# A change to a kernel

A Trainium2 kernel in raw Bass. Each change is traced through the code before it is run; then its result is given, and at the end why.

## The inputs

From the reference program:

~~~python
D_MODEL = 1024
BATCH = 1
SEQ = 256
DEPTH = 2
D_CONV = D_MODEL // 2
D_POOL = D_MODEL // 2
CONV_K = 31
POOL_WINDOWS = (2, 4, 8, 16)
N_POOL_GROUPS = len(POOL_WINDOWS)
POOL_GROUP = D_POOL // N_POOL_GROUPS
POOL_OUT_GROUP = D_MODEL // N_POOL_GROUPS
N_BRANCHES = 2
D_IN = 2 * D_CONV + D_POOL + N_BRANCHES * D_MODEL
N_EXPERT_GROUPS = 4
EXPERTS_PER_GROUP = 8
N_EXPERTS = N_EXPERT_GROUPS * EXPERTS_PER_GROUP
TOP_K = 2
D_EXPERT = D_MODEL // 4
N_MOD = 6
EPS = 1e-6
HEAD_DIM = 64
DIFF_HEADS = 4
DIFF_VDIM = 2 * HEAD_DIM
SB_HEADS = 8
DIFF_WIDTH = DIFF_HEADS * DIFF_VDIM
SB_WIDTH = SB_HEADS * HEAD_DIM
MIX_WIDTH = DIFF_WIDTH + SB_WIDTH
DIFF_QK = DIFF_HEADS * 2 * HEAD_DIM
SB_QK = SB_HEADS * HEAD_DIM
IN_WIDTH = 2 * DIFF_QK + DIFF_WIDTH + 2 * SB_QK + SB_WIDTH
Q_BLOCK = 128
PEER_HEADS = 8
N_KEYS = 128
N_EXPERTS_2 = N_KEYS * N_KEYS
PEER_TOPK = 16
HALF_Q = 128
QUERY_DIM = 2 * HALF_Q
TOKEN_CHUNK = 128
DEEPNORM_ALPHA = (2.0 * DEPTH) ** 0.25
LN_EPS = 1e-5
def setup_inputs(seed=0):
    out = dict(first_inputs(seed))
    for name, value in second_inputs(seed + 1).items():
        if name != "x":
            out[name + "_2"] = value
    return out
def setup_inputs(seed=0):
    import zlib
    import numpy as np
    out = dict(_drawn_inputs(seed))
    spreads = {}
    factors = {'conv_b': 3.312,
     'conv_ln_g': 2.701,
     'conv_ln_b': 4.582,
     'b_conv_out': 3.813,
     'b_router_group': 4.485,
     'b_router_expert': 4.693,
     'subln_g_2': 5.442}
    for name, (base, spread) in spreads.items():
        noise = np.random.default_rng([zlib.crc32(name.encode()), seed]).standard_normal(out[name].shape)
        drawn = base * np.exp(spread * noise) if base else spread * noise
        out[name] = __import__('jax').numpy.asarray(drawn.astype(out[name].dtype))
    for name, factor in factors.items():
        out[name] = (out[name] * factor).astype(out[name].dtype)
    return out
~~~

## The kernel

This version passes the check below. Parts that the changes do not touch are left out, as marked.

~~~python
import math
from contextlib import ExitStack
import concourse.bass as bass
import numpy as np
from concourse import mybir
F32 = mybir.dt.float32
BF16 = mybir.dt.bfloat16
F32R = mybir.dt.float32r
U32 = mybir.dt.uint32
ALU = mybir.AluOpType
ACT = mybir.ActivationFunctionType
AX = mybir.AxisListType
P = 128
D = 1024
T = 256
L = 2
KC = D // P
TH = T // P
CK = 31
DCONV = 512
CC = DCONV // P
NG, EPG = 4, 8
NE = NG * EPG
NR = NG + NE
EPS1, EPS2 = 1e-6, 1e-5
HD = 64
DH, SH = 4, 8
PH, PTOP, NK = 8, 16, 128
HP = PH * 2
NSEL = PH * PTOP
ALPHA = (2.0 * L) ** 0.25
NEG = -1.0e30
SLOTS = 3
TILE = 2048
HALF = TILE // 2
IN_T, POOL_T, CONV_T, OUT_T = 14, 1, 2, 4
J_IN = 0
J_POOL = J_IN + IN_T
J_CONV = J_POOL + POOL_T
J_OUT = J_CONV + CONV_T
J_MOE = J_OUT + OUT_T
TILES1 = J_MOE + 3 * NE
IN2_T, WO_T, WQ_T, KEY_T, U_T = 12, 4, 8, 1, NK // 2
J_WO = IN2_T
J_WQ = J_WO + WO_T
J_KEY = J_WQ + WQ_T
J_U = J_KEY + KEY_T
J_V = J_U + U_T
TILES2 = J_V + U_T
TILES = L * (TILES1 + TILES2)
HALVES1, HALVES2 = 2 * 3 * NE, 2 * 2 * U_T
C_V = 2 * U_T
ADA_G = 4
ADA_GROUPS = L * 6 * D // 256 // ADA_G
ADA_BUFS = 3
assert TILES1 % SLOTS == 0 and TILES2 % SLOTS == 0
HEAD = 10
G4 = T // 4
LB = 3
UN_POOL, UN_CONV, UN_OUT, UN_ROUT = 14, 18, 22, 26
UNITS1 = 27
UN_WO, UN_WQ, UN_SC, UN_U = 12, 16, 24, 32
# ... lines 63 to 66 left out
def columns(parts):
    at, out = 0, {}
    for name, n in parts:
        out[name] = (at, at + n)
        at += n
    return out, at
# ... lines 73 to 77 left out
COLC, NCOLC = columns([("final_g", KC), ("c", KC)])
def program(nc, w_ada, wstream, x_in, params1, params2, consts, inv_count, out):
    ctx = ExitStack()
    with ctx:
        def sb(name, shape, dt=F32):
            return ctx.enter_context(nc.sbuf_tensor(name, shape, dt))
        def sem(name):
            return ctx.enter_context(nc.semaphore(name))
        slot = [sb(f"slot{i}", [P, TILE]) for i in range(SLOTS)]
        w_hi = [sb(f"w_hi{i}", [P, HALF], F32R) for i in range(2)]
        w_lo = [sb(f"w_lo{i}", [P, HALF], F32R) for i in range(2)]
        arena = sb("arena", [P, NK, T])
# ... lines 90 to 103 left out
        eact = sb("eact", [P, 2, 2, T], F32R)
        lamb = sb("lamb", [P, 16])
        rsm = sb("rsm", [P, 16])
        REGION = nc.sbuf_usable_end // 32 * 32 - 4 * 2 * KC * T
        assert nc.sbuf_base <= REGION
        x_parts = nc.alloc_sbuf_tensor_at("x_parts", [P, 2, KC, T], F32R, offset=REGION)
        HOTS = 3
        hot = nc.alloc_sbuf_tensor_at("hot", [P, HOTS, 2, 4, P], F32, offset=REGION)
        gated_hot = nc.alloc_sbuf_tensor_at("gated_hot", [P, 2, 4, P], F32, offset=REGION + 4 * HOTS * 8 * P)
        x_hi, x_lo = x_parts[:, 0], x_parts[:, 1]
        act_hi = [x_parts[:, 0, b, :] for b in range(2)]
        act_lo = [x_parts[:, 1, b, :] for b in range(2)]
        def par(t, cols, name):
            a, b = cols[name]
            return t[:, a:b]
        def area(at, n):
            return arena[:, at:at + n, :]
        def flat(at, n):
            return arena[:, at:at + n, :].rearrange("p a b -> p (a b)")
        ADA_IN = [flat(32 * b, 32).rearrange("p (j k n) -> p j k n", j=ADA_G, k=KC) for b in range(ADA_BUFS)]
        ADA_SUM = [area(105 + ADA_G * b, ADA_G) for b in range(2)]
        SQ, H = area(0, 8), area(8, 8)
        UA, SG = area(16, 4), area(20, 4)
        GA, GB = area(24, 8), area(32, 8)
        YA, YB, MIX = area(40, 8), area(48, 8), area(56, 8)
        VPAD = flat(64, 5)[:, 0:CC * (T + CK - 1)].rearrange("p (c t) -> p c t", c=CC)
        UP, CV = area(69, 4), area(73, 4)
        PPAD = [flat(77 + 5 * i, 5)[:, 0:CC * (T + 16)].rearrange("p (c t) -> p c t", c=CC) for i in range(4)]
        PLD, INVC, TMP1 = area(97, 4), area(101, 4), area(105, 8)
        MEAN, VAR, RSTD = area(113, 1), area(114, 1), area(115, 1)
        CVN, CVS = area(116, 4), area(120, 4)
        RT = flat(73, 4)
        SGM, EACT, GU = area(77, 2), area(79, 2), area(81, 2)
        DIAG = flat(83, 1).rearrange("p (h t) -> p h t", h=TH)
        CMB = flat(84, 1)[:, 0:TH * NE].rearrange("p (h e) -> p h e", h=TH)
        DQ, DK, SQT, SKT = area(0, 4), area(4, 4), area(8, 4), area(12, 4)
        DV = flat(16, 4).rearrange("p (h n) -> p h n", h=TH)
        SV = flat(20, 4).rearrange("p (h n) -> p h n", h=TH)
        ALIBI = area(24, 8).rearrange("p (h b) t -> p h b t", h=DH)
        SCO = [area(32 + 2 * i, 2) for i in range(2)]
        EXO = [area(36 + 2 * i, 2) for i in range(2)]
        ATT = [area(40 + i, 1) for i in range(2)]
        ATT_T = area(42, 8).rearrange("p (h b) t -> p h b t", h=DH)
        DIFF, DSQ, DRS = area(50, 4), area(54, 4), area(58, 4)
        MIXT = area(62, 8)
        SW = 384
        ZS, NA, L1, LF, WW = (flat(70 + 6 * i, 6).rearrange("p (g t) -> p g t", g=4) for i in range(5))
        MASK = flat(100, 2)[:, 0:SW]
        YC, SQ2, TMP2 = area(0, 8), area(8, 8), area(16, 8)
        MEAN2, VAR2, RSTD2 = area(24, 1), area(25, 1), area(26, 1)
        QT = area(28, 16)
        SC = [flat(112 + 8 * h, 8).rearrange("p (s n) -> p s n", s=HP) for h in range(TH)]
        WORK = flat(64, 8).rearrange("p (s n) -> p s n", s=HP)
        CAND, CWORK = area(72, 8), area(80, 8)
        EQ = area(88, 8).rearrange("p (h j) (k a) -> p h j k a", h=PH, k=16)
        EQS = flat(88, 8).rearrange("p (s a) -> p s a", a=16)
        EQH = flat(88, 8).rearrange("p (h j a) -> p h j a", h=PH, j=16)
        TOPV = flat(96, 1).rearrange("p (s j) -> p s j", s=HP)
        TOPI = flat(97, 1).bitcast(U32).rearrange("p (s j) -> p s j", s=HP)
        TOPF = flat(98, 1).rearrange("p (h q j) -> p h q j", h=PH, q=2)
        BV = flat(99, 1)[:, 0:NSEL].rearrange("p (h j) -> p h j", h=PH)
        BP = flat(100, 1)[:, 0:NSEL].bitcast(U32)
        BPH = BP.rearrange("p (h j) -> p h j", h=PH)
        BA = flat(101, 1)[:, 0:NSEL].bitcast(U32)
        BB = flat(102, 1)[:, 0:NSEL].bitcast(U32)
        BF = flat(103, 1).rearrange("p (q s) -> p q s", q=2)
        BE = flat(104, 1).rearrange("p (t h j) -> p t h j", t=TH, h=PH)
        BS = flat(105, 1)[:, 0:TH * PH].rearrange("p (t h) -> p t h", t=TH)
        picks = flat(106, 3).rearrange("p (q t s) -> p q t s", q=3, t=TH)
        acc = ctx.enter_context(nc.psum_tensor("acc", [P, 4, 512], F32))
        lin = [ctx.enter_context(nc.psum_tensor(f"lin{i}", [P, 512], F32)) for i in range(LB)]
        stat = ctx.enter_context(nc.psum_tensor("stat", [P, 512], F32))
        accT = acc[:, :, :].rearrange("p b (c t) -> p (b c) t", c=2)
        G_PS, U_PS, C_PS = lin[0], lin[1], lin[2]
        w_loaded = [sem(f"w_loaded{i}") for i in range(SLOTS)]
        slot_free = [sem(f"slot_free{i}") for i in range(SLOTS)]
        hi_ready = sem("hi_ready")
        split_ready = sem("split_ready")
        half_done = sem("half_done")
# ... lines 183 to 226 left out
        def _(sp):
            sp.dma_start(cst[:, :], consts[:, :]).then_inc(small_loaded, 16)
            with sp.Fori(0, ADA_GROUPS // ADA_BUFS) as i:
                for b in range(ADA_BUFS):
                    sp.wait_ge(ada_free, i * ADA_BUFS + b + 1)
                    for j in range(ADA_G):
                        sp.dma_start(flat(32 * b + KC * j, KC), w_ada[i * (ADA_BUFS * ADA_G) + (b * ADA_G + j)])\
                          .then_inc(ada_loaded[b], 16)
            with sp.Fori(0, TILES // SLOTS) as i:
                for s in range(SLOTS):
                    sp.wait_ge(slot_free[s], i + 1)
                    sp.dma_start(slot[s][:, :], wstream[i * SLOTS + s]).then_inc(w_loaded[s], 16)
        @block.gpsimd
# ... lines 240 to 283 left out
        def _(pe):
            mm = nc.tensor.matmul
            def loaded(count, j):
                pe.wait_ge(w_loaded[j % SLOTS], (count + j // SLOTS + 1) * 16)
                return slot[j % SLOTS]
            def column_sum(value, src, n):
                pe.wait_ge(stat_in, value)
                for k in range(n):
                    last = mm(stat[:, 0:T], ones[:, :], src[:, k, :], start=(k == 0), stop=(k == n - 1))
                last.then_inc(stat_out, 1)
            def linear(count, j, rhs, unit, base_unit):
                w = loaded(count, j)
                pe.wait_ge(lin_free, base_unit + unit + 1)
                bank = lin[unit % LB]
                wv = w[:, :].rearrange("p (k n) -> p k n", k=KC)
                for n in range(2):
                    for k in range(KC):
                        last = mm(bank[:, n * T:(n + 1) * T], wv[:, k, n * P:(n + 1) * P], rhs[:, k, :],
                                  start=(k == 0), stop=(k == KC - 1))
                last.then_inc(slot_free[j % SLOTS], 1)
            for s in range(SLOTS):
                pe.sem_inc(slot_free[s], 1)
            pe.sem_inc(half_done, 2)
            pe.sem_inc(sums_used, 2)
# ... lines 308 to 311 left out
            def open_acc():
                for b in range(4):
                    mm(acc[:, b, :], zeros[:, :], zeros[:, 0:1].to_broadcast([P, 512]), start=True, stop=False)
            def close_acc(done):
                for b in range(4):
                    last = mm(acc[:, b, :], zeros[:, :], zeros[:, 0:1].to_broadcast([P, 512]), start=False, stop=True)
                last.then_inc(done, 1)
            def products(out, hi, lo, x, start, stop):
                n = len(x)
                for i, (cols_, (xh, xl)) in enumerate(x):
                    mm(out, hi[:, cols_], xh, start=(start and i == 0), stop=False)
                    mm(out, hi[:, cols_], xl, start=False, stop=False)
                    last = mm(out, lo[:, cols_], xh, start=False, stop=(stop and i == n - 1))
                return last
            def half_ready(rings, c, j0, parity):
                j = j0 + c // 2
                if c % 2 == 0:
                    pe.wait_ge(split_ready, parity + c // 2 + 1)
                else:
                    pe.wait_ge(slot_free[j % SLOTS], rings + j // SLOTS + 2)
                return w_hi[c % 2], w_lo[c % 2]
# ... lines 333 to 340 left out
            with pe.Fori(0, L) as l:
# ... lines 342 to 349 left out
                for g in range(CC):
                    pe.wait_ge(lin_free, units + UN_POOL + g + 1)
                    bank = lin[(UN_POOL + g) % LB]
                    for n in range(2):
                        last = mm(bank[:, n * T:(n + 1) * T], w[:, (2 * g + n) * P:(2 * g + n + 1) * P],
                                  PLD[:, g, :], start=True, stop=True)
                    last.then_inc(slot_free[J_POOL % SLOTS] if g == CC - 1 else part_done, 1)
                column_sum(l * 4 + 2, CV, CC)
                column_sum(l * 4 + 3, SQ, CC)
                pe.wait_ge(cvs_ready, l + 1)
                for j in range(CONV_T):
                    w = loaded(rings, J_CONV + j)[:, :].rearrange("p (k n) -> p k n", k=CC)
                    for half in range(2):
                        u = UN_CONV + 2 * j + half
                        pe.wait_ge(lin_free, units + u + 1)
                        for n in range(2):
                            for k in range(CC):
                                m = (2 * half + n) * P
                                last = mm(lin[u % LB][:, n * T:(n + 1) * T], w[:, k, m:m + P], CVS[:, k, :],
                                          start=(k == 0), stop=(k == CC - 1))
                        last.then_inc(slot_free[(J_CONV + j) % SLOTS] if half else part_done, 1)
                pe.wait_ge(mixed_ready, l + 1)
                for j in range(OUT_T):
# ... lines 373 to 381 left out
                last.then_inc(part_done, 1)
                pe.wait_ge(lin_free, units + UNITS1 + LB)
                open_acc()
                parity = l * (HALVES1 // 2)
                e0 = l * NE
                pe.wait_ge(h2_split, l + 1)
                def expert_in(c, i, e, bank, free):
                    pe.wait_ge(free, e + 1)
                    for n in range(2):
                        hi, lo = half_ready(rings + i, c + n, J_MOE, parity + i * 3)
                        x = [(slice(k * P, (k + 1) * P), (x_hi[:, k, :], x_lo[:, k, :])) for k in range(KC)]
                        products(bank[:, n * T:(n + 1) * T], hi, lo, x, True, True).then_inc(half_done, 1)
                def spread_weights(e):
                    pe.wait_ge(diag_ready, e + 1)
                    for th in range(TH):
                        last = mm(C_PS[:, th * P:(th + 1) * P], ones[:, :], DIAG[:, th, :], start=True, stop=True)
                    last.then_inc(up_done, 1)
                def expert_down(c, i, e):
                    pe.wait_ge(eact_ready, e + 2)
                    for half in range(2):
                        hi, lo = half_ready(rings + i, c + half, J_MOE, parity + i * 3)
                        for n in range(4):
                            x = [(slice(k * 512 + n * P, k * 512 + (n + 1) * P), (eact[:, 0, k, :], eact[:, 1, k, :]))
                                 for k in range(2)]
                            last = products(accT[:, 4 * half + n, :], hi, lo, x, False, False)
                        last.then_inc(half_done, 1)
# ... lines 408 to 418 left out
            with pe.Fori(0, L) as l:
# ... lines 420 to 423 left out
                for j in range(IN2_T):
                    if j in (4, 5, 10, 11):
# ... lines 426 to 428 left out
                        for th in range(TH):
                            for k in range(KC):
                                last = mm(lin[j % LB][:, th * T:(th + 1) * T], xT[:, k, th * P:(th + 1) * P],
                                          wv[:, k, :], start=(k == 0), stop=(k == KC - 1))
                        last.then_inc(slot_free[j % SLOTS], 1)
                    else:
                        linear(rings, j, xT, j, units)
                def scores(d):
                    b, h = divmod(d, DH)
                    if d >= 2:
                        pe.wait_ge(smax_ready, l * 8 + d - 1)
                    for m in range(2):
                        r = slice(m * HD, (m + 1) * HD)
                        last = mm(acc[:, 2 * (d % 2) + m, 0:(b + 1) * P], DQ[r, h, b * P:(b + 1) * P],
                                  DK[r, h, 0:(b + 1) * P], start=True, stop=True)
                    last.then_inc(sc_done, 1)
                pe.wait_ge(lin_free, units + IN2_T + LB)
                scores(0)
                scores(1)
# ... lines 448 to 502 left out
                for j in range(WQ_T):
                    linear(rings, J_WQ + j, xT, UN_WQ + j, units)
                pe.wait_ge(lin_free, units + UN_SC + LB)
                pe.wait_ge(x3_split, l + 1)
                w = loaded(rings, J_KEY)[:, :].rearrange("p (s n) -> p s n", s=HP)
                for s in range(8):
                    th, q = divmod(s, 4)
                    pe.wait_ge(lin_free, units + UN_SC + s + 1)
                    for a in range(4):
                        hp = 4 * q + a
                        last = mm(lin[(UN_SC + s) % LB][:, a * P:(a + 1) * P], QT[:, hp, th * P:(th + 1) * P],
                                  w[:, hp, :], start=True, stop=True)
                    last.then_inc(slot_free[J_KEY % SLOTS] if s == 7 else part_done, 1)
                parity = l * (HALVES2 // 2) + L * (HALVES1 // 2)
                x = [(slice(k * P, (k + 1) * P), (x_hi[:, k, :], x_lo[:, k, :])) for k in range(KC)]
                def u_tile(j, i):
                    pe.wait_ge(lin_free, units + i * SLOTS + (UN_U + j + 1))
                    for a in range(2):
                        hi, lo = half_ready(rings + i, 2 * j + a, J_U, parity + i * SLOTS)
                        products(lin[(UN_U + j) % LB][:, a * T:(a + 1) * T], hi, lo, x, True, True)\
                            .then_inc(half_done, 1)
# ... lines 524 to 537 left out
                def gate_group(g, i):
                    n = l * G4 + i * 6 + g
                    pe.wait_ge(scaled_hot, n + 1)
                    for t in range(4):
                        last = mm(acc[:, g % HOTS, t * P:(t + 1) * P], gated_hot[:, g % 2, t, :],
                                  hot[:, g % HOTS, 1, t, :], start=True, stop=True)
                    last.then_inc(g_done, 1)
# ... lines 545 to 551 left out
                def v_tile(j, i):
                    for a in range(2):
                        hi, lo = half_ready(rings + i, 2 * j + a, J_V, parity + i * SLOTS + U_T)
                        for n in range(KC):
                            last = products(accT[:, n, :], hi, lo,
                                            [(slice(n * P, (n + 1) * P), (act_hi[a], act_lo[a]))], False, False)
                        last.then_inc(half_done, 1)
# ... lines 559 to 566 left out
        def _(act):
            A = nc.scalar.activation
            def tile_through(rings, j):
                act.wait_ge(slot_free[j % SLOTS], rings + j // SLOTS + 2)
            def high_part(rings, c, j0, number, arena_col=None):
                j = j0 + c // 2
                act.wait_ge(w_loaded[j % SLOTS], (rings + j // SLOTS + 1) * 16)
                act.wait_ge(half_done, number + c + 1)
                if arena_col is not None:
                    A(act_hi[c % 2].unsqueeze(1), arena[:, bass.ds(arena_col, 1), :], ACT.Copy)
                A(w_hi[c % 2][:, :], slot[j % SLOTS][:, (c % 2) * HALF:(c % 2 + 1) * HALF], ACT.Copy)\
                    .then_inc(hi_ready, 1)
            def halves_done(number):
                act.wait_ge(half_done, number + 2)
            def unit1(l, u):
                part = {14: 1, 15: 2, 16: 3, UN_CONV: 4, UN_CONV + 2: 5, UN_ROUT: 6}
                if u in part:
                    act.wait_ge(part_done, l * PARTS1 + part[u])
                elif u < UN_POOL:
                    tile_through(l * (TILES1 // SLOTS), J_IN + u)
                elif u < UN_CONV:
                    tile_through(l * (TILES1 // SLOTS), J_POOL)
                elif u < UN_OUT:
                    tile_through(l * (TILES1 // SLOTS), J_CONV + (u - UN_CONV) // 2)
                else:
                    tile_through(l * (TILES1 // SLOTS), J_OUT + u - UN_OUT)
                return lin[u % LB]
            def unit2(l, u):
                count = l * (TILES2 // SLOTS) + L * TILES1 // SLOTS
                if UN_SC <= u < UN_SC + 7:
                    act.wait_ge(part_done, l * PARTS2 + (L * PARTS1 + u - UN_SC + 1))
                elif u < UN_WO:
                    tile_through(count, u)
                elif u < UN_WQ:
                    tile_through(count, J_WO + u - UN_WO)
                elif u < UN_SC:
                    tile_through(count, J_WQ + u - UN_WQ)
                else:
                    tile_through(count, J_KEY)
                return lin[u % LB]
            def root(value, src, dst):
                act.wait_ge(var_ready, value)
                A(dst, src, ACT.Sqrt).then_inc(std_ready, 1)
# ... lines 610 to 613 left out
            with act.Fori(0, L) as l:
# ... lines 615 to 648 left out
                root(l * 3 + 3, VAR, RSTD)
                A(RT[:, 0:TH * NR], unit1(l, UN_ROUT)[:, 0:TH * NR], ACT.Copy).then_inc(lin_free, 1)
                rings, number = l * (TILES1 // SLOTS), l * HALVES1
                high_part(rings, 0, J_MOE, number)
                high_part(rings, 1, J_MOE, number)
# ... lines 654 to 656 left out
                A(RT[:, 200:216], RT[:, 200:216], ACT.Exp).then_inc(re_ready, 1)
                def expert_silu(e, halves):
                    halves_done(halves)
                    act.wait_ge(eact_ready, l * NE + e + 1)
                    A(SGM, G_PS[:, :].rearrange("p (c t) -> p c t", c=2), ACT.Silu).then_inc(silu_done, 1)
                high_part(rings, 2, J_MOE, number)
                high_part(rings, 3, J_MOE, number)
                expert_silu(0, number + 2)
                high_part(rings, 4, J_MOE, number)
                with act.Fori(0, NE - 1) as i:
                    high_part(rings + i, 5, J_MOE, number + i * 6)
                    high_part(rings + i, 6, J_MOE, number + i * 6)
                    high_part(rings + i, 7, J_MOE, number + i * 6)
                    expert_silu(i + 1, number + i * 6 + 6)
                    high_part(rings + i, 8, J_MOE, number + i * 6)
                    high_part(rings + i, 9, J_MOE, number + i * 6)
                    high_part(rings + i, 10, J_MOE, number + i * 6)
                high_part(rings, HALVES1 - 1, J_MOE, number)
# ... lines 675 to 679 left out
            with act.Fori(0, L) as l:
# ... lines 681 to 683 left out
                for j in range(IN2_T):
# ... lines 685 to 688 left out
                    else:
                        dst = {0: DQ, 1: DK, 3: SQT, 4: SKT}[which][:, 2 * half:2 * half + 2]
                    A(dst, bank, ACT.Copy).then_inc(lin_free, 1)
                def soft(d):
                    b = d // DH
                    act.wait_ge(smax_ready, l * 8 + d + 1)
                    for m in range(2):
                        last = A(EXO[d % 2][:, m, 0:(b + 1) * P], SCO[d % 2][:, m, 0:(b + 1) * P], ACT.Exp,
                                 bias=rsm[:, 4 * (d % 2) + m:4 * (d % 2) + m + 1],
                                 accum_out=rsm[:, 4 * (d % 2) + 2 + m:4 * (d % 2) + 3 + m])
                    last.then_inc(e_ready, 1)
                def move(d):
                    b, h = divmod(d, DH)
                    act.wait_ge(tr_done, l * 8 + d + 1)
                    A(ATT_T[:, h, 0:b + 1, b * P:(b + 1) * P],
                      lin[d % 2][:, 0:(b + 1) * P].rearrange("p (k q) -> p k q", k=b + 1),
                      ACT.Copy).then_inc(tr_out, 1)
                soft(0)
                for d in range(8):
# ... lines 708 to 710 left out
                act.wait_ge(dpv_done, l + 1)
                A(DIFF, accT[:, 0:4, :], ACT.Copy).then_inc(dpv_out, 1)
                act.wait_ge(dvar_ready, l + 1)
                A(DRS, DRS, ACT.Sqrt).then_inc(dstd_ready, 1)
                for w4 in range(2):
# ... lines 716 to 723 left out
                    A(MIXT[:, 4 + 2 * w4:6 + 2 * w4], stat[:, :].rearrange("p (c t) -> p c t", c=2),
                      ACT.Copy).then_inc(spv_out, 1)
                for j in range(WO_T):
                    A(TMP2[:, 2 * j:2 * j + 2], unit2(l, UN_WO + j)[:, :].rearrange("p (c t) -> p c t", c=2),
                      ACT.Copy).then_inc(lin_free, 1)
                root(L * 3 + 1 + l * 2 + 1, VAR2, RSTD2)
                for j in range(WQ_T):
                    A(QT[:, 2 * j:2 * j + 2], unit2(l, UN_WQ + j)[:, :].rearrange("p (c t) -> p c t", c=2),
                      ACT.Copy).then_inc(lin_free, 1)
                for s in range(8):
                    th, q = divmod(s, 4)
                    A(SC[th][:, 4 * q:4 * q + 4, :],
                      unit2(l, UN_SC + s)[:, :].rearrange("p (a n) -> p a n", a=4),
                      ACT.Copy).then_inc(lin_free, 1)
                rings = l * (TILES2 // SLOTS) + L * TILES1 // SLOTS
                number = l * HALVES2 + L * HALVES1
                def gelu(j, i):
                    halves_done(number + i * 6 + (2 * j + 2))
                    A(arena[:, bass.ds(i * 6 + 2 * j, 2), :],
                      lin[(UN_U + j) % LB][:, :].rearrange("p (c t) -> p c t", c=2), ACT.Gelu).then_inc(lin_free, 1)
                def u_steps(i):
                    for s in range(SLOTS):
                        high_part(rings + i, 2 * s + 1, J_U, number + i * 6)
                        high_part(rings + i, 2 * s + 2, J_U, number + i * 6)
                        gelu(s, i)
                high_part(rings, 0, J_U, number)
# ... lines 750 to 756 left out
                A(picksT[:, 0:2, :], acc[:, 2, :].rearrange("p (q t) -> p q t", q=2), ACT.Copy)
                A(picksT[:, 2, :], acc[:, 3, 0:T], ACT.Copy).then_inc(ptr_out, 1)
                with act.Fori(HEAD, U_T // SLOTS) as i:
                    u_steps(i)
                high_part(rings, 2 * U_T - 1, J_U, number)
                gelu(U_T - 1, 0)
                def scale_group(g, i):
                    n = l * G4 + i * 6 + g
                    act.wait_ge(hot_ready, n + 1)
                    act.wait_ge(g_done, n + 1)
                    for t in range(4):
                        last = A(gated_hot[:, g % 2, t, :], hot[:, g % HOTS, 0, t, :], ACT.Identity,
                                 scale=picksT[:, 2, bass.ds(i * 24 + (4 * g + t), 1)])
                    last.then_inc(scaled_hot, 1)
# ... lines 771 to 776 left out
                with act.Fori(0, U_T // SLOTS) as i:
                    for c in range(2 * SLOTS):
                        high_part(rings + i, c, J_V, number + i * 6 + C_V, i * 6 + c)
                for c in range(U_T // SLOTS * 6, 2 * U_T):
                    high_part(rings, c, J_V, number + C_V, c)
                act.wait_ge(v_done, l + 1)
                A(TMP2, accT, ACT.Copy).then_inc(v_out, 1)
                root(L * 3 + 1 + l * 2 + 2, VAR2, RSTD2)
            act.wait_ge(final_ready, 1)
# ... lines 786 to 788 left out
        def _(dve):
            V = nc.vector
            TT, TS, STT = V.tensor_tensor, V.tensor_scalar, V.scalar_tensor_tensor
            def over(ap, n):
                return ap.to_broadcast([P, n, T])
            def rstd(sum_value, root_value, src_bank, n, eps, var, dst):
                dve.wait_ge(stat_out, sum_value)
                TS(var[:, 0, :], src_bank, 1.0 / n, eps, ALU.mult, ALU.add).then_inc(var_ready, 1)
                dve.wait_ge(std_ready, root_value)
                V.reciprocal(dst[:, 0, :], dst[:, 0, :])
                dve.drain()
            def squares(src, dst):
                TT(dst, src, src, ALU.mult).then_inc(stat_in, 1)
            def modulated(dst, gains, shifts):
                TT(dst, xT[:, :, :], over(RSTD, KC), ALU.mult)
                dve.drain()
                for k in range(KC):
                    if shifts is None:
                        TS(xT[:, k, :], dst[:, k, :], gains[:, k:k + 1], None, ALU.mult)
                    else:
                        TS(dst[:, k, :], dst[:, k, :], gains[:, k:k + 1], shifts[:, k:k + 1], ALU.mult, ALU.add)
            def low_part(c, j, number, arena_col=None):
                dve.wait_ge(hi_ready, number + c + 1)
                if arena_col is not None:
                    TT(act_lo[c % 2].unsqueeze(1), arena[:, bass.ds(arena_col, 1), :], act_hi[c % 2].bitcast(F32).unsqueeze(1),
                       ALU.subtract)
                TT(w_lo[c % 2][:, :], slot[j % SLOTS][:, (c % 2) * HALF:(c % 2 + 1) * HALF], w_hi[c % 2][:, :].bitcast(F32),
                   ALU.subtract).then_inc(slot_free[j % SLOTS] if c % 2 else split_ready, 1)
            dve.sem_inc(eact_ready, 1)
            dve.sem_inc(ada_free, ADA_BUFS)
# ... lines 819 to 841 left out
            with dve.Fori(0, L) as l:
                units = l * UNITS1
                def moved(u):
                    dve.wait_ge(lin_free, units + u + 1 + LB)
                squares(xT[:, :, :], SQ)
                rstd(l * 4 + 1, l * 3 + 1, stat[:, 0:T], D, EPS1, VAR, RSTD)
# ... lines 848 to 918 left out
                def r(a, *shape):
                    n = int(np.prod(shape))
                    v = RT[:, a:a + n]
                    if len(shape) == 2:
                        return v.rearrange("p (h n) -> p h n", h=shape[0])
                    if len(shape) == 3:
                        return v.rearrange("p (h g n) -> p h g n", h=shape[0], g=shape[1])
                    return v
# ... lines 927 to 936 left out
                def wide(ap, n):
                    return ap.unsqueeze(2).to_broadcast([P, TH, n])
# ... lines 939 to 1002 left out
                def diagonal(e):
                    for th in range(TH):
                        last = TS(DIAG[:, th, :], ident[:, :], CMB[:, th, bass.ds(e, 1)], None, ALU.mult)
                    last.then_inc(diag_ready, 1)
                def expert_act(e):
                    dve.wait_ge(silu_done, l * NE + e + 2)
                    dve.wait_ge(up_done, l * NE + e + 1)
                    TT(GU, SGM, U_PS[:, :].rearrange("p (c t) -> p c t", c=2), ALU.mult)
                    dve.drain()
                    TT(GU, GU, C_PS[:, 0:T].unsqueeze(1).to_broadcast([P, 2, T]), ALU.mult)
                    dve.drain()
                    V.tensor_copy(eact[:, 0], GU)
                    dve.drain()
                    TT(eact[:, 1], GU, eact[:, 0].bitcast(F32), ALU.subtract).then_inc(eact_ready, 1)
# ... lines 1017 to 1053 left out
            with dve.Fori(0, L) as l:
# ... lines 1055 to 1057 left out
                def moved2(u):
                    dve.wait_ge(lin_free, units + u + 1 + LB)
# ... lines 1060 to 1071 left out
                def shifted(d):
                    b, h = divmod(d, DH)
                    kv = (b + 1) * P
                    s = SCO[d % 2]
                    dve.wait_ge(sc_done, l * 8 + d + 1)
                    STT(s[:, :, 0:kv], acc[:, 2 * (d % 2):2 * (d % 2) + 2, 0:kv], HD ** -0.5,
                        ALIBI[:, h, b, 0:kv].unsqueeze(1).to_broadcast([P, 2, kv]), ALU.mult, ALU.add)
                    dve.drain()
                    a = 4 * (d % 2)
                    V.tensor_reduce(rsm[:, a:a + 2], s[:, :, 0:kv], AX.X, ALU.max)
                    dve.drain()
                    TS(rsm[:, a:a + 2], rsm[:, a:a + 2], -1.0, None, ALU.mult).then_inc(smax_ready, 1)
# ... lines 1084 to 1201 left out
                HEAD_C = HEAD * 6 - 1
                for c in range(HEAD_C):
                    low_part(c, J_U + c // 2, number)
                    next(work, None)
                    if c == HEAD_C - 12:
                        for _ in work:
                            pass
# ... lines 1209 to 1224 left out
                def hot_rows(g, i):
                    at = bass.ds(i * 24 + 4 * g, 4)
                    TT(hot[:, g % HOTS], iota[:, :].unsqueeze(1).unsqueeze(1).to_broadcast([P, 2, 4, P]),
                       picksT[:, 0:2, at].unsqueeze(3).to_broadcast([P, 2, 4, P]), ALU.is_equal)\
                        .then_inc(hot_ready, 1)
                def apply_gates(g, i):
                    dve.wait_ge(g_done, l * G4 + i * 6 + g + 3)
                    a = arena[:, :, bass.ds(i * 24 + 4 * g, 4)]
                    TT(a, a, acc[:, g % HOTS, :].rearrange("p (t n) -> p n t", t=4), ALU.mult)
                dve.wait_ge(ptr_out, l + 1)
                dve.wait_ge(lin_free, units + UNITS2 + LB)
                V.memset(lamb[:, 8:9], 0.0)
                for g in range(HOTS):
# ... lines 1238 to 1256 left out
            dve.drain().then_inc(final_ready, 1)
def rsm_wide(arena):
    return arena[:, 127, 0:2 * HD]
def kernel(**inputs):
# ... lines 1261 to 1264 left out
    def cols(v):
        return v.reshape(-1, P).T
    def rows(v):
        return np.broadcast_to(v.reshape(1, -1), (P, v.size))
    def k_tiles(w, order=None):
        n = w.shape[1] // 256
        t = w.reshape(-1, P, n, 256).transpose(2, 1, 0, 3).reshape(n, P, -1)
        return t if order is None else t[order]
    stream = np.zeros((TILES, P, TILE), f32)
    at = 0
    def put(t):
        nonlocal at
        stream[at:at + t.shape[0], :, 0:t.shape[2]] = t
        at += t.shape[0]
    def halved(t):
        return t.reshape(-1, P, KC, 2, P).transpose(0, 1, 3, 2, 4).reshape(-1, P, TILE)
# ... lines 1281 to 1328 left out
    for name in arrays:
        arrays[name] = np.ascontiguousarray(arrays[name])
        aps[name] = nc.dram_tensor(name, arrays[name].shape, F32, kind="ExternalInput").ap()
    out = nc.dram_tensor("out", (P, KC, T), F32, kind="ExternalOutput").ap()
# ... lines 1333 to 1336 left out
~~~

## The check

Each version is built for the chip and then run in the instruction-level simulator with its race detector on. The run must end, and the outputs must be finite and agree with the reference within bounds. A version can fail by a data race, a semaphore race, a deadlock, NaN or inf, wrong values, a read of memory that it has not written, or a refusal by the build. The simulator fills memory that was never written with NaN and refuses most reads of bytes that still belong to an earlier tile.

## Change 1, to the kernel above

~~~diff
--- before.py
+++ after.py
@@ -54,7 +54,7 @@
 ADA_GROUPS = L * 6 * D // 256 // ADA_G
 ADA_BUFS = 3
 assert TILES1 % SLOTS == 0 and TILES2 % SLOTS == 0
-HEAD = 10
+HEAD = 13
 G4 = T // 4
 LB = 3
 UN_POOL, UN_CONV, UN_OUT, UN_ROUT = 14, 18, 22, 26
@@ -153,9 +153,9 @@
         MEAN2, VAR2, RSTD2 = area(24, 1), area(25, 1), area(26, 1)
         QT = area(28, 16)
         SC = [flat(112 + 8 * h, 8).rearrange("p (s n) -> p s n", s=HP) for h in range(TH)]
-        WORK = flat(64, 8).rearrange("p (s n) -> p s n", s=HP)
-        CAND, CWORK = area(72, 8), area(80, 8)
-        EQ = area(88, 8).rearrange("p (h j) (k a) -> p h j k a", h=PH, k=16)
+        CAND = area(80, 8)
+        WORK = flat(88, 8).rearrange("p (s n) -> p s n", s=HP)
+        CWORK = area(88, 8)
         EQS = flat(88, 8).rearrange("p (s a) -> p s a", a=16)
         EQH = flat(88, 8).rearrange("p (h j a) -> p h j a", h=PH, j=16)
         TOPV = flat(96, 1).rearrange("p (s j) -> p s j", s=HP)
@@ -179,6 +179,8 @@
         slot_free = [sem(f"slot_free{i}") for i in range(SLOTS)]
         hi_ready = sem("hi_ready")
         split_ready = sem("split_ready")
+        act_lo_ready = sem("act_lo_ready")
+        hi_used = sem("hi_used")
         half_done = sem("half_done")
         ada_loaded = [sem(f"ada_loaded{i}") for i in range(ADA_BUFS)]
         ada_free, part_sums, sums_used = sem("ada_free"), sem("part_sums"), sem("sums_used")
@@ -304,6 +306,7 @@
             for s in range(SLOTS):
                 pe.sem_inc(slot_free[s], 1)
             pe.sem_inc(half_done, 2)
+            pe.sem_inc(hi_used, 2)
             pe.sem_inc(sums_used, 2)
             pe.sem_inc(g_done, 2)
             pe.wait_ge(consts_made, 1)
@@ -316,20 +319,29 @@
                 for b in range(4):
                     last = mm(acc[:, b, :], zeros[:, :], zeros[:, 0:1].to_broadcast([P, 512]), start=False, stop=True)
                 last.then_inc(done, 1)
-            def products(out, hi, lo, x, start, stop):
-                n = len(x)
-                for i, (cols_, (xh, xl)) in enumerate(x):
-                    mm(out, hi[:, cols_], xh, start=(start and i == 0), stop=False)
-                    mm(out, hi[:, cols_], xl, start=False, stop=False)
-                    last = mm(out, lo[:, cols_], xh, start=False, stop=(stop and i == n - 1))
-                return last
-            def half_ready(rings, c, j0, parity):
-                j = j0 + c // 2
+            def half_tile(rings, c, j0, pairs, outs, closed, x_low=None):
+                pe.wait_ge(hi_ready, pairs * 2 + c + 1)
+                hi, lo = w_hi[c % 2], w_lo[c % 2]
+                for out_, terms in outs:
+                    for i, (cols_, x) in enumerate(terms):
+                        mm(out_, hi[:, cols_], x[0], start=(closed and i == 0), stop=False)
+                if x_low is not None:
+                    pe.wait_ge(act_lo_ready, x_low)
+                for out_, terms in outs:
+                    for cols_, x in terms:
+                        last = mm(out_, hi[:, cols_], x[1], start=False, stop=False)
+                last.then_inc(hi_used, 1)
                 if c % 2 == 0:
-                    pe.wait_ge(split_ready, parity + c // 2 + 1)
+                    pe.wait_ge(split_ready, pairs + c // 2 + 1)
                 else:
+                    j = j0 + c // 2
                     pe.wait_ge(slot_free[j % SLOTS], rings + j // SLOTS + 2)
-                return w_hi[c % 2], w_lo[c % 2]
+                for out_, terms in outs:
+                    for i, (cols_, x) in enumerate(terms):
+                        last = mm(out_, lo[:, cols_], x[0], start=False, stop=(closed and i == len(terms) - 1))
+                last.then_inc(half_done, 1)
+            def whole_x(k):
+                return slice(k * P, (k + 1) * P), (x_hi[:, k, :], x_lo[:, k, :])
             with pe.Fori(0, ADA_GROUPS // 2) as i:
                 for b in range(2):
                     pe.wait_ge(part_sums, i * 2 + b + 1)
@@ -382,15 +394,14 @@
                 last.then_inc(part_done, 1)
                 pe.wait_ge(lin_free, units + UNITS1 + LB)
                 open_acc()
-                parity = l * (HALVES1 // 2)
+                pairs = l * (HALVES1 // 2)
                 e0 = l * NE
                 pe.wait_ge(h2_split, l + 1)
                 def expert_in(c, i, e, bank, free):
                     pe.wait_ge(free, e + 1)
                     for n in range(2):
-                        hi, lo = half_ready(rings + i, c + n, J_MOE, parity + i * 3)
-                        x = [(slice(k * P, (k + 1) * P), (x_hi[:, k, :], x_lo[:, k, :])) for k in range(KC)]
-                        products(bank[:, n * T:(n + 1) * T], hi, lo, x, True, True).then_inc(half_done, 1)
+                        half_tile(rings + i, c + n, J_MOE, pairs + i * 3,
+                                  [(bank[:, n * T:(n + 1) * T], [whole_x(k) for k in range(KC)])], True)
                 def spread_weights(e):
                     pe.wait_ge(diag_ready, e + 1)
                     for th in range(TH):
@@ -399,12 +410,10 @@
                 def expert_down(c, i, e):
                     pe.wait_ge(eact_ready, e + 2)
                     for half in range(2):
-                        hi, lo = half_ready(rings + i, c + half, J_MOE, parity + i * 3)
-                        for n in range(4):
-                            x = [(slice(k * 512 + n * P, k * 512 + (n + 1) * P), (eact[:, 0, k, :], eact[:, 1, k, :]))
-                                 for k in range(2)]
-                            last = products(accT[:, 4 * half + n, :], hi, lo, x, False, False)
-                        last.then_inc(half_done, 1)
+                        outs = [(accT[:, 4 * half + n, :],
+                                 [(slice(k * 512 + n * P, k * 512 + (n + 1) * P), (eact[:, 0, k, :], eact[:, 1, k, :]))
+                                  for k in range(2)]) for n in range(4)]
+                        half_tile(rings + i, c + half, J_MOE, pairs + i * 3, outs, False)
                 expert_in(0, 0, e0, G_PS, silu_done)
                 expert_in(2, 0, e0, U_PS, eact_ready)
                 spread_weights(e0)
@@ -513,14 +522,12 @@
                         last = mm(lin[(UN_SC + s) % LB][:, a * P:(a + 1) * P], QT[:, hp, th * P:(th + 1) * P],
                                   w[:, hp, :], start=True, stop=True)
                     last.then_inc(slot_free[J_KEY % SLOTS] if s == 7 else part_done, 1)
-                parity = l * (HALVES2 // 2) + L * (HALVES1 // 2)
-                x = [(slice(k * P, (k + 1) * P), (x_hi[:, k, :], x_lo[:, k, :])) for k in range(KC)]
+                pairs = l * (HALVES2 // 2) + L * (HALVES1 // 2)
                 def u_tile(j, i):
                     pe.wait_ge(lin_free, units + i * SLOTS + (UN_U + j + 1))
                     for a in range(2):
-                        hi, lo = half_ready(rings + i, 2 * j + a, J_U, parity + i * SLOTS)
-                        products(lin[(UN_U + j) % LB][:, a * T:(a + 1) * T], hi, lo, x, True, True)\
-                            .then_inc(half_done, 1)
+                        half_tile(rings + i, 2 * j + a, J_U, pairs + i * SLOTS,
+                                  [(lin[(UN_U + j) % LB][:, a * T:(a + 1) * T], [whole_x(k) for k in range(KC)])], True)
                 with pe.Fori(0, HEAD) as i:
                     for s in range(SLOTS):
                         u_tile(s, i)
@@ -551,11 +558,9 @@
                 open_acc()
                 def v_tile(j, i):
                     for a in range(2):
-                        hi, lo = half_ready(rings + i, 2 * j + a, J_V, parity + i * SLOTS + U_T)
-                        for n in range(KC):
-                            last = products(accT[:, n, :], hi, lo,
-                                            [(slice(n * P, (n + 1) * P), (act_hi[a], act_lo[a]))], False, False)
-                        last.then_inc(half_done, 1)
+                        outs = [(accT[:, n, :], [(slice(n * P, (n + 1) * P), (act_hi[a], act_lo[a]))]) for n in range(KC)]
+                        half_tile(rings + i, 2 * j + a, J_V, pairs + i * SLOTS + U_T, outs, False,
+                                  l * (2 * U_T) + i * (2 * SLOTS) + (2 * j + a + 1))
                 with pe.Fori(0, U_T // SLOTS) as i:
                     for s in range(SLOTS):
                         v_tile(s, i)
@@ -571,11 +576,12 @@
             def high_part(rings, c, j0, number, arena_col=None):
                 j = j0 + c // 2
                 act.wait_ge(w_loaded[j % SLOTS], (rings + j // SLOTS + 1) * 16)
-                act.wait_ge(half_done, number + c + 1)
+                act.wait_ge(hi_used, number + c + 1)
+                last = A(w_hi[c % 2][:, :], slot[j % SLOTS][:, (c % 2) * HALF:(c % 2 + 1) * HALF], ACT.Copy)
                 if arena_col is not None:
-                    A(act_hi[c % 2].unsqueeze(1), arena[:, bass.ds(arena_col, 1), :], ACT.Copy)
-                A(w_hi[c % 2][:, :], slot[j % SLOTS][:, (c % 2) * HALF:(c % 2 + 1) * HALF], ACT.Copy)\
-                    .then_inc(hi_ready, 1)
+                    act.wait_ge(half_done, number + c + 1)
+                    last = A(act_hi[c % 2].unsqueeze(1), arena[:, bass.ds(arena_col, 1), :], ACT.Copy)
+                last.then_inc(hi_ready, 1)
             def halves_done(number):
                 act.wait_ge(half_done, number + 2)
             def unit1(l, u):
@@ -811,7 +817,8 @@
                 dve.wait_ge(hi_ready, number + c + 1)
                 if arena_col is not None:
                     TT(act_lo[c % 2].unsqueeze(1), arena[:, bass.ds(arena_col, 1), :], act_hi[c % 2].bitcast(F32).unsqueeze(1),
-                       ALU.subtract)
+                       ALU.subtract).then_inc(act_lo_ready, 1)
+                dve.wait_ge(half_done, number + c + 1)
                 TT(w_lo[c % 2][:, :], slot[j % SLOTS][:, (c % 2) * HALF:(c % 2 + 1) * HALF], w_hi[c % 2][:, :].bitcast(F32),
                    ALU.subtract).then_inc(slot_free[j % SLOTS] if c % 2 else split_ready, 1)
             dve.sem_inc(eact_ready, 1)
@@ -1204,8 +1211,7 @@
                     low_part(c, J_U + c // 2, number)
                     next(work, None)
                     if c == HEAD_C - 12:
-                        for _ in work:
-                            pass
+                        assert next(work, "done") == "done"
                         dve.drain().then_inc(bl_ready, 1)
                 dve.wait_ge(be_ready, l + 1)
                 V.tensor_reduce(BS, BE, AX.X, ALU.add)
~~~

### Trace

1. The hunks in order.
 - `HEAD` 10 to 13: head loops on PE, ACT and DVE, and `HEAD_C = HEAD * 6 - 1` goes from 59 to 77.
 - `WORK` moves from columns 64-71 to 88-95, `CAND` from 72-79 to 80-87, `CWORK` from 80-87 to 88-95; `EQ` is deleted, `EQS` and `EQH` stay on 88-95.
 - New semaphores `act_lo_ready` and `hi_used`; PE seeds `hi_used` with 2.
 - `products` and `half_ready` give way to `half_tile`, with passes hi·x0, hi·x1, lo·x0.
 - `expert_in`, `expert_down`, `u_tile`, `v_tile` call it; `parity` becomes `pairs`.
 - ACT `high_part` waits on `hi_used` before `w_hi`, and on `half_done` only before `act_hi`.
 - DVE `low_part` increments `act_lo_ready` and waits on `half_done` before `w_lo`.
 - DVE: the loop that drained `work` at c == HEAD_C - 12 becomes an assertion that it is exhausted.

2. Head columns. `gelu` writes `bass.ds(i * 6 + 2 * j, 2)`. With i = 12, j = 2 the columns are 76 and 77, so the head writes 0-77 (formerly 0-59). Do the routing temporaries collide? The new ones start at 80: `CAND` 80-87, `WORK`/`CWORK`/`EQS`/`EQH` 88-95, then `TOPV` 96 up to `picks` 106-108, and `SC` 112-127. Old `WORK` 64-71 and `CAND` 72-79 would have been hit; they moved. The head stays below 80. `QT` at 28-43 is read by PE score matmuls before u_tile on PE, and gelu follows u_tile's `half_done`; that closes it as it did with columns 0-59.

3. What else lives in 60-77 in the second block? `MIXT` 62-69, `ZS` 70-75, `NA` 76-81, `DSQ`/`DRS` 54-61. `MIXT` is consumed by the WO matmuls, which precede `UN_WQ` on PE. WO outputs reach ACT through `unit2`, and every score unit follows. `ZS` and `NA` finish before `MIXT` is complete. All are earlier than the head.

4. `WORK` and `CWORK` now share 88-95, with `EQS`. The users are in left-out lines (top16, routing): top16 of the scores uses `WORK`, `CAND` is built from `TOPV`, top16 of `CAND` uses `CWORK`, then `EQS`/`EQH`. All are DVE work. Does any of it overlap? The names suggest sequential phases on one queue, with drains in lines not printed. VectorE without a wait or an explicit drain can show stale reads, but a later phase that writes these columns is the same pattern as reuse of `EQS`. Deleting `EQ` is safe only if unseen lines do not name it; `EQS`, `EQH` cover the same bytes. The deciding lines are left out. Interleaving two halves through a generator remains sequential if one generator runs after another.

5. Work exhaustion. The assertion `next(work, "done") == "done"` at c = 77 - 12 = 65 follows `next(work, None)` for c = 0..65, which is 66 steps. Formerly c = 47, so 48 steps and a drain loop. The number of yields is in left-out lines; whether it is at most 66 cannot be decided. A failure would be an assertion in the builder. The assertion's text suggests it was counted against 66.

6. Timing of `bl_ready` at c = 65: who waits? ACT after the head loop does left-out work up to `ptr_out`, and `be_ready`, of which DVE waits after the low parts. Head loop on ACT: `u_steps(i)` for i = 0..12 emits high parts 1..78, and gelu 0..38. After it, ACT handles the softmax exp and waits on `bl_ready`. DVE's c runs 0..76, needing `hi_ready` only up to 77 halves. Can ACT finish high part 78 with DVE at most at 76? `high_part` 78 waits `hi_used >= number + 79`; seed 2, so 77 halves used, i.e. halves 0..76. Half 76's hi pass needs only `hi_ready` and its predecessors. But PE half 77's lo pass needs low part 77. `gelu(38)` needs `half_done >= number + 78 + 2`, so halves 0..77 all done, including low part 77. Does that deadlock?

7. Compare the old code: HEAD = 10, HEAD_C = 59, so low parts 0..58 precede `be_ready`; gelu(29), in the head loop, needs half 59 done and low part 59. The same offset existed, so the order of left-out lines decides: lines 1209-1224 after the BS reduction, with further low parts. ACT's `be_ready` must thus come before the last gelu, in lines 750-756 left out. An ACT head of HEAD - 1 trips and an unrolled last trip would fit `HEAD_C` = 6·HEAD − 1. With HEAD symbolic the relation is preserved. What changes is ACT's run-ahead: it no longer waits for `half_done` before `w_hi`, only loosens. The head count on PE is symbolic too, and `U_T // SLOTS` = 21 exceeds 13.

8. Half-buffer protocol. `high_part` c waits `hi_used >= number + c + 1`. At c = 2, that is 3: seed 2 plus half 0's hi passes. So `w_hi[0]` is overwritten after PE finished reading it. But DVE also reads `w_hi[0]` in low part 0. Does anything order that read before the overwrite? Low part 0 does `dve.wait_ge(half_done, 1)`, then subtracts `w_hi[0]` and increments `split_ready`. PE's hi pass on half 0 increments `hi_used` to 3 with no dependence on DVE's low part 0. ACT's high part 2 waits `w_loaded` for slot 1 and `hi_used >= 3`. Neither is a DVE event. Formerly `half_done >= 3` required the lo pass of half 0, which came after `split_ready`.

9. Is there an indirect order? For c = 2, ACT's preceding instruction is high part 1, gated by `hi_used >= 2` and a load. `w_loaded` of slot 1 depends on slot 1's previous `slot_free`, released by an earlier odd low part, before low part 0. In a steady case c = 8: `hi_used >= 9` means halves 0..6's hi passes. PE is in order and half 6's hi pass follows half 5's lo pass, so low parts 0..5 are done, not low part 6. High part 8 loads from slot j % 3 of tile j0+4, freed by low part 3 of tile j0+1. So the read of `w_hi[0]` in low part 6 and the write in high part 8 are not ordered through these.

10. Could ACT's own waits close it? In the MoE, `high_part` 8 follows `expert_silu(i + 1, number + i * 6 + 6)`: `half_done >= 8`, halves 0..5 (of that trip) done. Then high part 8 with low part 6 unordered; high part 9 writes `w_hi[1]`, last read by low part 7, and waits `hi_used >= 10`, halves 0..7's hi passes. Half 7's hi pass follows half 6's lo pass, so low part 6 is covered but not 7. In the U loop, high part 2 precedes gelu(0). In the V loop with `arena_col`, only `act_hi` waits on `half_done`, after the `w_hi` write. So no wait covers it.

11. Can it also corrupt? If ACT overwrites `w_hi[0]` with half 2 before low part 0 reads it, `w_lo` is wrong. DVE is frequently busy with `work` or `expert_act`, so PE's hi passes can complete first. Either way the accesses are unordered and a race detector needs no bad timing.

12. Remaining places. `w_lo[c%2]` write: `half_done >= number + c + 1` covers half c-2's lo pass. `act_hi` write: `half_done >= c + 1` covers half c-2, whose lo pass reads `act_hi` after `act_lo_ready`, hence after DVE's `act_lo` subtraction. `act_lo` rewrite follows `hi_ready` c, later than that `half_done`. V count: l·128 + i·6 + 2j + a + 1 matches one increment per half. Accumulation: hi pass first term has start, the lo pass last has stop; for `closed` there is one out per call, and `open_acc` starts the accT banks otherwise.

13. Forecast. The first unordered pair is ACT's write of `w_hi[c % 2]` in `high_part` c against DVE's read of it in `low_part` c - 2, first met at c = 2 of the MoE. `hi_used` does not speak for DVE's `low_part` c - 2. A data race should be reported. Less likely, an unseen line (generator count, use of `EQ`) stops the build first.

Verdict before the run: it fails with a data race (chance of passing: 5 in 100).

### Result

The version failed with a data race.

~~~text
RaceCondition: Single-core race (core 0)
READ(w_hi0) without proper synchronization with prior op WRITE(w_hi0) which is Activation instruction #55, but this READ is only synchronized with Activation instructions through #52.
Prior Instruction I-3207 : ACT Activation wait:S[hi_used]>=R[Activation_tmp_3204] out=[dt.float32r@w_hi0_set:[[1024, 128], [1, 1024]]] in=[dt.float32@slot2_set:[[2048, 128], [1, 1024]], 0, 1, 0] func=ActivationFunctionType.Copy  update:S[hi_ready]++1
Current Instruction I-4594 : DVE TensorTensor wait:S[half_done]>=R[DVE_tmp_4590] out=[dt.float32r@w_lo0_set:[[1024, 128], [1, 1024]]] in=[dt.float32@slot1_set:[[2048, 128], [1, 1024]], dt.float32@w_hi0_set:[[1024, 128], [1, 1024]]] op=AluOpType.subtract  update:S[split_ready]++1
~~~

## Trying a fix

Step 8 found this fault. The write is ACT #55 from `slot2`, `high_part` 4 (`J_MOE` is 21); the unprotected read, from `slot1`, is DVE's `low_part` 2. `hi_used` counts only PE. A repair must order DVE's reads before the overwrite too; all halves share these two functions.

~~~diff
--- before.py
+++ after.py
@@ -182,4 +182,5 @@
         act_lo_ready = sem("act_lo_ready")
         hi_used = sem("hi_used")
+        hi_read = sem("hi_read")
         half_done = sem("half_done")
         ada_loaded = [sem(f"ada_loaded{i}") for i in range(ADA_BUFS)]
@@ -578,4 +579,5 @@
                 act.wait_ge(w_loaded[j % SLOTS], (rings + j // SLOTS + 1) * 16)
                 act.wait_ge(hi_used, number + c + 1)
+                act.wait_ge(hi_read, number + c + 1)
                 last = A(w_hi[c % 2][:, :], slot[j % SLOTS][:, (c % 2) * HALF:(c % 2 + 1) * HALF], ACT.Copy)
                 if arena_col is not None:
@@ -822,5 +824,7 @@
                 TT(w_lo[c % 2][:, :], slot[j % SLOTS][:, (c % 2) * HALF:(c % 2 + 1) * HALF], w_hi[c % 2][:, :].bitcast(F32),
                    ALU.subtract).then_inc(slot_free[j % SLOTS] if c % 2 else split_ready, 1)
+                dve.drain().then_inc(hi_read, 1)
             dve.sem_inc(eact_ready, 1)
+            dve.sem_inc(hi_read, 2)
             dve.sem_inc(ada_free, ADA_BUFS)
             V.memset(zeros[:, :], 0.0).then_inc(zeros_made, 1)
~~~

With the seed of 2, `high_part` c waits until the drain behind `low_part` c - 2 has counted its read of `w_hi[c % 2]`. The former wait on `half_done` already implied that low part, so no new cycle of waits is expected. The count advances once per half, as `hi_used` does. The remaining risk is a second race, hidden so far, in the moved routing columns or in left-out lines. Chance of passing: 83 in 100.

The patched version passed the check.

The pass shows that `hi_read` orders DVE's read before ACT's overwrite in the simulator; the patched version was not run on a chip. The patch cures the fault and keeps the early release by `hi_used`. It gives up some freedom on DVE: a drain after each low part stands before DVE's next work. For odd c, `tile_through(rings, j - 1)` on ACT would also have waited for that read; the drain's need was not tested alone.

## Why change 1 failed

A buffer may be overwritten only after every engine's reads of it. The rule comes from the code and the message; the Trainium skill's overview says engines run in parallel and order only through semaphores. In the passing kernel `half_done` guarded the write: the `lo` matmul before it needed `split_ready` or `slot_free`, hence DVE's read. A chip could compute `w_lo` from the wrong half.

The trace in hindsight. Step 8 decided it, and step 10 found no other wait that closes it.

Step 13, "first met at c = 2 of the MoE", is false for the reported pair: the write at c = 2 takes `slot1`, while the message's write takes `slot2`, which is c = 4 in the MoE. Lines left out stand between `high_part` 1 and 2 and likely order c = 2.

Step 9, "released by an earlier odd low part", is false for c = 2 of the MoE: tile 22 follows tile 19, an OUT tile, in slot 1. Its "ACT's preceding instruction is high part 1" is false there too: the `ACT.Exp` on `RT[:, 200:216]` stands between `high_part` 1 and 2.

Step 10's example at c = 8 passes over the wait on `eact_ready` in `expert_silu`, a count that DVE raises; left-out lines decide whether that wait covers `low_part` 6. At c = 4 of the first layer the same wait asks only for the seed, so it does not cover `low_part` 2.

Step 6, "`u_steps(i)` for i = 0..12", rests on a left-out loop and is likely false, as is step 7's "`gelu(29)`, in the head loop": the loop likely ends one trip earlier, as step 7 itself suggests.

Steps 4, 5 and 7 rested on left-out lines. The patch touches neither the new columns, the exhaustion assertion nor `HEAD` = 13, so its pass settles those doubts for the patched version in the simulator. Its drains also wait for DVE's earlier work, the routing steps between low parts included, so the pass does not show that the moved columns would be ordered without them.

To carry over. When a buffer's release moves to an earlier semaphore, list every engine that reads the buffer and check that the waits before the overwrite, taken together, follow each of those reads. Here the matmul's early release dropped the wait that had covered VectorE's subtraction.
